# A change to a kernel

A Trainium2 kernel in Tile for eight cores. Each change is traced through the code before it is run; then its result is given, and at the end why.

## The inputs

From the reference program:

~~~python
D_MODEL = 1024
BATCH = 1
SEQ = 1024
DEPTH = 2
RMS_EPS = 1e-5
CONV_WIDTH = 4
MLSTM_HEADS = 4
MLSTM_DH = D_MODEL // (2 * MLSTM_HEADS)
MLSTM_W = MLSTM_HEADS * MLSTM_DH
MLSTM_CHUNK = 64
DIFF_HEADS = 4
DIFF_DH = D_MODEL // (4 * DIFF_HEADS)
DIFF_DV = 2 * DIFF_DH
DIFF_QK_W = DIFF_HEADS * DIFF_DH
DIFF_W = DIFF_HEADS * DIFF_DV
Q_BLOCK = 128
AB_SPLITS = (2 * MLSTM_W, MLSTM_W, MLSTM_W, MLSTM_HEADS, MLSTM_HEADS,
             2 * DIFF_QK_W, 2 * DIFF_QK_W, DIFF_W)
AB_IN = sum(AB_SPLITS)
AB_OUT_IN = MLSTM_W + DIFF_W
SSM_INNER = 2 * D_MODEL
SSM_HEADDIM = 64
SSM_HEADS = SSM_INNER // SSM_HEADDIM
SSM_STATE = 128
SSM_GROUPS = 8
SSM_HPG = SSM_HEADS // SSM_GROUPS
SSM_CONV_CH = SSM_INNER + 2 * SSM_GROUPS * SSM_STATE
SSM_IN = SSM_INNER + SSM_CONV_CH + SSM_HEADS
SSM_CHUNK = 64
D_FF = 4 * D_MODEL
kernel_name = "hybrid_mlstm_diffattn_mamba2"
~~~

The reference program's inputs, by name, type and shape, before any split over the cores:

~~~text
x: bfloat16 [1, 1024, 1024]
norm_mix_g: bfloat16 [2, 1024]
norm_mlp_g: bfloat16 [2, 1024]
ab_w_in: bfloat16 [1, 1024, 3592]
ab_conv_w: bfloat16 [1, 4, 1024]
ab_conv_b: bfloat16 [1, 1024]
ab_i_bias: bfloat16 [1, 4]
ab_f_bias: bfloat16 [1, 4]
ab_mnorm_g: bfloat16 [1, 512]
ab_lam_q1: bfloat16 [1, 64]
ab_lam_k1: bfloat16 [1, 64]
ab_lam_q2: bfloat16 [1, 64]
ab_lam_k2: bfloat16 [1, 64]
ab_dnorm_g: bfloat16 [1, 512]
ab_w_out: bfloat16 [1, 1024, 1024]
ssm_w_in: bfloat16 [1, 1024, 6176]
ssm_conv_w: bfloat16 [1, 4, 4096]
ssm_conv_b: bfloat16 [1, 4096]
ssm_dt_bias: bfloat16 [1, 32]
ssm_a_log: bfloat16 [1, 32]
ssm_d: bfloat16 [1, 32]
ssm_norm_g: bfloat16 [1, 2048]
ssm_w_out: bfloat16 [1, 2048, 1024]
mlp_w1: bfloat16 [2, 1024, 4096]
mlp_w2: bfloat16 [2, 4096, 1024]
final_g: bfloat16 [1024]
~~~

## The kernel

This version passes the check below. Parts that the changes do not touch are left out, as marked.

~~~python
import math
import ml_dtypes
import numpy as np
from concourse import bass, mybir
P = 128
BF = mybir.dt.bfloat16
F32 = mybir.dt.float32
A = mybir.ActivationFunctionType
O = mybir.AluOpType
AX = mybir.AxisListType
D = 1024
HT = 512
EPS = 1e-5
LAM_INIT = 0.8 - 0.6 * math.exp(-0.3 * 0)
# ... lines 15 to 17 left out
LN_SET = "natural_log_exp_and_others"
# ... lines 19 to 21 left out
def _tables():
    i = np.arange(P)
    ident = np.eye(P)
    upper = (i[:, None] <= i[None, :]).astype(np.float64)
# ... lines 26 to 28 left out
    square = np.concatenate([ident, upper, lower_strict, future, ones], axis=1)
    alibi = np.zeros((8, 2, D))
    pos = np.arange(D)
# ... lines 32 to 40 left out
class Net:
    def __init__(self, tc, ins, outs):
        self.tc, self.nc, self.ins, self.out = tc, tc.nc, ins, outs[0]
    def ps(self, dtype=F32, free=512):
        return self.psum.tile([P, free], dtype, name="ps", tag="ps", bufs=self.banks[0])
    def pj(self, dtype=F32, free=512):
        return self.psum.tile([P, free], dtype, name="pj", tag="pj", bufs=self.banks[1])
    def mm(self, out, lhsT, rhs, start, stop):
        return self.nc.tensor.matmul(out, lhsT, rhs, start=start, stop=stop)
    def pn(self):
        return self.psum.tile([P, 512], F32, name="pn", tag="pn", bufs=self.banks[2])
    def banked(self, name, ps, pj, pn=0):
        self.banks = (ps, pj, pn)
        return self.tc.tile_pool(name=name, bufs=1, space=bass.MemoryType.PSUM, reuse_waits="tile")
    def after(self, inst, prev, sync=False):
        if inst is None or prev is None:
# ... lines 57 to 59 left out
        self.tc.add_manual_dep(
            get(inst), get(prev).name, mybir.DependencyInfo(kind, mybir.DependencyReason.DATA),
            reason="issue order")
    def log1p_exp(self, out, x):
        nc = self.nc
        nc.scalar.preload_act_table_set(LN_SET)
        nc.scalar.activation(out, x, A.Exp)
        nc.scalar.activation(out, out, A.Ln, bias=self.one)
    def load_inputs(self):
        nc, ins, cst = self.nc, self.ins, self.cst
# ... lines 70 to 74 left out
        self.gx = self.mx.tile([8, P], BF, name="gx")
        nc.scalar.dma_start(out=self.gx[:], in_=ins["norm_mix_g"][0, :].rearrange("(r c) -> r c", c=P))
        nc.scalar.preload_act_table_set(LN_SET)
        early = self.mx.tile([20, P], BF, name="early")
        self.xa = []
        for i in range(4):
            t = self.wk.tile([P, D], BF, name=f"xa{i}", tag=f"pb{i % 2}", bufs=2)
            nc.sync.dma_start(out=t[:], in_=ins["x"][0, P * i:P * i + P, :])
            self.xa.append(t)
        self.xo = self.mx.tile([P, D], BF, name="xo")
        for half in range(2):
            nc.sync.dma_start(
                out=self.xo[64 * half:64 * half + 64, :],
                in_=ins["x"][0, bass.ds(pid * 64 + HT * half, 64), :],
            )
        self.ident, self.upper, self.lstrict, self.future, self.ones = (
            sq[:, P * j:P * (j + 1)] for j in range(5)
        )
        late = cst.tile([P, P], BF, name="late")
        nc.gpsimd.memset(late[:], 0.0)
        hs = bass.ds(h4 * P, P)
        self.small = small = cst.tile([P, 24], BF, name="small")
        def bcast(eng, c0, src_ap, n):
            eng.dma_start(out=small[:, c0:c0 + n], in_=src_ap.broadcast_to([P, n]))
        wab = self.mx.tile([P, 8, 520], BF, name="wab")
        src = ins["ab_w_in"][0].rearrange("(k p) c -> p k c", p=P)
        base = pid * P + (pid // 4) * 1544
        nc.sync.dma_start(out=wab[:, :, 512:520], in_=src[:, :, 2048:2056])
        nc.sync.dma_start(out=wab[:, :, 384:512], in_=src[:, :, bass.ds(h4 * P + 1536, P)])
        for j in (2, 0, 1):
            nc.sync.dma_start(out=wab[:, :, P * j:P * j + P], in_=src[:, :, bass.ds(base + 512 * j, P)])
        self.wab = wab
        self.wgate = self.mx.tile([P, 8, 2], BF, name="wgate")
        s = nc.sync
        s.dma_start(out=early[R_MQ:R_MQ + 4, :], in_=ins["ab_conv_w"][0, :, hs])
        s.dma_start(out=early[R_MK:R_MK + 4, :], in_=ins["ab_conv_w"][0, :, bass.ds(h4 * P + 512, P)])
        bcast(s, 0, ins["ab_i_bias"][0:1, :], 4)
        bcast(s, 4, ins["ab_f_bias"][0:1, :], 4)
# ... lines 113 to 118 left out
        self.raw = [self.mx.tile([P, 3 + D], BF, name=f"raw{j}") for j in range(2)]
        self.qk = [self.mx.tile([P, D], BF, name=f"qk{j}") for j in range(2)]
        self.QA = [self.qk[0], self.raw[0]]
        self.KA = [self.qk[1], self.raw[1]]
        alibi = nc.inline_tensor(al_np.reshape(16, D), name="tab_alibi")
        for m in range(2):
            s.dma_start(out=self.KA[m][64:66, 0:D], in_=alibi[bass.ds(pid * 2, 2), :])
        lam4 = self.mx.tile([P, 4, 64], BF, name="lam4")
        for j, n in enumerate(("ab_lam_q1", "ab_lam_k1", "ab_lam_q2", "ab_lam_k2")):
            s.dma_start(out=lam4[:, j, :], in_=ins[n][0:1, :].broadcast_to([P, 64]))
# ... lines 129 to 132 left out
    def late_loads(self):
        nc, ins, late, pid, s = self.nc, self.ins, self.late, self.pid, self.nc.sync
# ... lines 135 to 138 left out
        def bcast(c0, src_ap, n):
            self.after(s.dma_start(out=self.small[:, c0:c0 + n], in_=src_ap.broadcast_to([P, n])), g)
# ... lines 141 to 168 left out
    def load_ring(self, src, n, first=0):
        out = []
        for k in range(first, first + n):
            t = self.wpool.tile([P, D], BF, name="wr", tag="wr")
# ... lines 173 to 175 left out
    def prep(self):
        nc, cst, wk = self.nc, self.cst, self.wk
# ... lines 178 to 187 left out
        pw = self.pj()
        for _ in range(6):
            self.mm(pw[:], self.ident, self.one_row[:], True, True)
        pg = self.ps(BF, D)
# ... lines 192 to 194 left out
        self.hs0 = self.mx.tile([P, 8, 64], BF, name="hs0")
        self.h0 = self.ev0
        xs = self.xa + [self.xo]
        st = cst.tile([P, 5, 2], F32, name="st0")
        xns = {}
        def stat(i):
            xn = wk.tile([P, D], BF, name="xn", tag="dT", bufs=2)
            nc.scalar.activation(xn[:], xs[i][:], A.Square, accum_out=st[:, i, 0:1])
            nc.scalar.activation(st[:, i, 1:2], st[:, i, 0:1], A.Ln, scale=1.0 / D, bias=self.eps)
            xns[i] = xn
        def scale(i):
            nc.scalar.activation(st[:, i, 1:2], st[:, i, 1:2], A.Exp, scale=-0.5)
            nc.vector.tensor_scalar(xns[i][:], xs[i][:], st[:, i, 1:2], None, op0=O.mult)
        def turn(i):
            pt = self.ps(BF, D)
            for k in range(8):
                nc.tensor.transpose(pt[:, P * k:P * k + P], xns[i][:, P * k:P * k + P], self.ident)
            p3 = pt[:].rearrange("p (k t) -> p k t", k=8)
            if i < 4:
                h0a = self.ev0[0][:].rearrange("p k r t -> p k (r t)")
                nc.vector.tensor_tensor(h0a[:, :, P * i:P * i + P], p3,
                                        gcol[:].unsqueeze(2).broadcast_to([P, 8, P]), op=O.mult)
            else:
                nc.vector.tensor_tensor(self.hs0[:], p3[:, :, 64:128],
                                        gcol[:].unsqueeze(2).broadcast_to([P, 8, 64]), op=O.mult)
        stat(0)
        scale(0)
        for i in range(1, 5):
            stat(i)
            scale(i)
# ... lines 225 to 230 stand in the diff
        nc.gpsimd.tensor_copy(self.f_ones[:], self.ones)
        self.f_ident = cst.tile([P, P], F32, name="f_ident")
        nc.gpsimd.tensor_copy(self.f_ident[:], self.ident)
        self.f_lstrict = cst.tile([P, P], F32, name="f_lstrict")
        nc.gpsimd.tensor_copy(self.f_lstrict[:], self.lstrict)
        self.ecols = cst.tile([P, 20], F32, name="ecols")
        self.xres = [cst.tile([P, 8, 64], BF, name=f"xr0_{h}") for h in range(2)]
        self.late_loads()
    def early_cols(self):
        nc = self.nc
        pr = self.pj(BF, D)
        nc.tensor.transpose(pr[:, 0:20], self.early[:], self.ident[0:20, 0:20])
        nc.vector.tensor_copy(self.ecols[:], pr[:, 0:20])
        self.scale_w1(0, range(8), nc.gpsimd)
    def own_rows(self):
        nc = self.nc
        px = self.pj(BF, D)
        for k in range(8):
            nc.tensor.transpose(px[:, P * k:P * k + P], self.xo[:, P * k:P * k + P], self.ident)
        p3 = px[:].rearrange("p (k t) -> p k t", k=8)
        for h in range(2):
            nc.scalar.copy(self.xres[h][:], p3[:, :, 64 * h:64 * h + 64])
    def late_prep(self):
        nc = self.nc
        pr = self.ps(BF, D)
        nc.tensor.transpose(pr[:, 0:P], self.late[:], self.ident)
        self.lcols = self.cst.tile([P, P], F32, name="lcols")
        nc.vector.tensor_copy(self.lcols[:], pr[:, 0:P])
    def col(self, r):
        return self.ecols[:, r:r + 1] if r < L0 else self.lcols[:, r - L0:r - L0 + 1]
    def scale_w1(self, l, ks, eng):
        for k in ks:
            eng.tensor_scalar(
                self.w1[l][:, k, :], self.w1[l][:, k, :],
                self.col((R_GM0, R_GM1)[l] + k), None, op0=O.mult)
# ... lines 266 to 279 left out
    def project(self, ev, wt, c0):
        ps = self.pj()
        for k in range(8):
            self.mm(ps[:], wt[:, k, c0:c0 + P], self.rhs(ev, k), k == 0, k == 7)
        return ps
    def mlstm_setup(self):
        nc, pool = self.nc, self.mx
        h4 = self.pid % 4
        nc.vector.tensor_copy(self.wgate[:, :, 0:1], self.wab[:, :, bass.ds(h4 + 512, 1)])
        nc.vector.tensor_copy(self.wgate[:, :, 1:2], self.wab[:, :, bass.ds(h4 + 516, 1)])
        nc.vector.tensor_copy(self.wab[:, :, 512:514], self.wgate[:])
        nc.vector.memset(self.raw[0][:, 0:3], 0.0)
        nc.vector.memset(self.raw[1][:, 0:3], 0.0)
        nc.vector.memset(self.vext[:, :, 128:129], 1.0)
        nc.vector.memset(self.pre[:, 0:1], 0.0)
    def mlstm_setup2(self):
        nc, pool = self.nc, self.mx
# ... lines 297 to 303 left out
    def m_values(self, hf, st, b):
        nc, wk = self.nc, self.wk
        ev = self.h0[hf]
        nb = 4 * hf
        if b == 0:
            st["og", hf] = wk.tile([P, 4, P], F32, name="og", tag="th", bufs=2)
        pv = self.pj()
        for k in range(8):
            self.mm(pv[:, 0:258], ev[:, k, 2 * b:2 * b + 2, :].rearrange("p r t -> p (r t)"),
                    self.wab[:, k, 256:514], k == 0, k == 7)
        nc.vector.tensor_copy(st["G"][:, :, nb + b:nb + b + 1], pv[:, 256:258].unsqueeze(2))
        nc.vector.tensor_copy(self.vext[:, nb + b, 0:128], pv[:, 0:128])
        nc.scalar.copy(st["og", hf][:, b, :], pv[:, 128:256])
    def s8(self, st, name):
        st[name] = self.wk.tile([P, 8], F32, name=name, tag=f"{name}8")
        return st[name]
    def m_gate1(self, st):
        nc = self.nc
        G = st["G"]
        f1 = self.s8(st, "f1")
        nc.vector.tensor_scalar(f1[:], G[:, 1, :], self.gb[:, 1:2], None, op0=O.add)
        na = self.s8(st, "na")
        nc.vector.scalar_tensor_tensor(na[:], f1[:], -1.0, f1[:], op0=O.mult, op1=O.min)
        nc.scalar.activation(na[:], na[:], A.Exp)
        nc.scalar.activation(na[:], na[:], A.Ln, bias=self.one)
        lf = self.s8(st, "lf")
        nc.vector.scalar_tensor_tensor(lf[:], f1[:], 0.0, na[:], op0=O.min, op1=O.subtract)
        nc.vector.tensor_tensor_scan(self.pre[:, 1:9], lf[:], self.zero.broadcast_to([P, 8]),
                                     self.pre[:, 0:1], op0=O.add, op1=O.add)
    def m_gate2(self, st):
        nc, wk = self.nc, self.wk
        pF = self.ps()
        self.mm(pF[:, 0:8], self.f_upper[:], st["lf"][:], True, False)
        self.mm(pF[:, 0:8], self.f_ones[:], self.pre[:, 0:8], False, True)
        F = self.s8(st, "F")
        nc.vector.tensor_copy(F[:], pF[:, 0:8])
        nc.vector.scalar_tensor_tensor(self.u[:], st["G"][:, 0, :], self.gb[:, 0:1], F[:], op0=O.add, op1=O.subtract)
        for hf in range(2):
            st["du", hf] = du = wk.tile([P, 4, P], F32, name="du", tag="du", bufs=2)
            for b in range(4):
                c = 4 * hf + b
                nc.vector.tensor_scalar(du[:, b, :], self.f_ident[:], self.u[:, c:c + 1], None, op0=O.mult)
        nc.vector.tensor_scalar(self.ub[:], self.u[:], LN_SCALE, None, op0=O.add)
    def m_gate3(self, hf, st):
        nc = self.nc
        pU = self.ps()
        self.mm(pU[:], self.f_ones[:], st["du", hf][:].rearrange("p b t -> p (b t)"), True, True)
        init = 0.0 if hf == 0 else self.Mb[0][:, 511:512]
        nc.vector.tensor_tensor_scan(self.Mb[hf][:], pU[:], self.zero.broadcast_to([P, HT]), init,
                                     op0=O.max, op1=O.max)
    def m_diag(self, hf, st):
        nc, wk = self.nc, self.wk
        u = self.u[:, 4 * hf:4 * hf + 4]
        dd = wk.tile([P, 4, P], F32, name="dd", tag="du", bufs=2)
        Mb3 = self.Mb[hf][:].rearrange("p (b t) -> p b t", b=4)
        nc.vector.tensor_tensor(dd[:], Mb3, u.unsqueeze(2).broadcast_to([P, 4, P]), op=O.subtract)
        nc.vector.tensor_scalar(dd[:], dd[:], 0.0, None, op0=O.max)
        st["ed", hf] = ed = wk.tile([P, 4, P], BF, name="ed", tag=f"ed{hf}")
# ... lines 362 to 377 stand in the diff
        nc = self.nc
# ... lines 379 to 385 stand in the diff
        self.nc.scalar.copy(self.raw[qi][:, 3 + t0:3 + t0 + HT], ps[:])
    def m_conv(self, hf, qi):
        nc = self.nc
        t0 = HT * hf
        pc = self.pj()
        for j in range(4):
            self.mm(pc[:], self.mdiag[:, 4 * qi + j, :], self.raw[qi][:, t0 + j:t0 + j + HT], j == 0, False)
        self.mm(pc[:], self.mdiag[:, 8 + qi, :], self.one_row[:], False, True)
# ... lines 394 to 419 stand in the diff
        ss = wk.tile([P, 4], F32, name="ss", tag=f"ss{hf}")
        junk = wk.tile([P, P], BF, name="jk", tag="jk")
        st["m", hf] = m = wk.tile([P, 4], F32, name="m", tag=f"m{hf}")
        den = wk.tile([P, 4], F32, name="den", tag=f"den{hf}")
        for b in range(4):
            dst = pN[b // 2][:, 129 * (b % 2):129 * (b % 2) + 129]
            for j in range(nb + b + 1):
                self.mm(dst, st["PT", hf][j][:, P * b:P * b + P], self.vext[:, j, :], j == 0, j == nb + b)
            if b % 2:
                i = b // 2
                for c in (b - 1, b):
                    nc.scalar.activation(junk[:], pN[i][:, 129 * (c % 2):129 * (c % 2) + 128], A.Square,
# ... lines 432 to 437 stand in the diff
        nc.vector.tensor_tensor(m[:], m[:], ss[:], op=O.add)
    def m_out(self, hf, st):
        nc = self.nc
        m = st["m", hf]
        nc.scalar.activation(m[:], m[:], A.Ln, scale=1.0 / P)
        nc.scalar.activation(m[:], m[:], A.Exp, scale=-0.5)
        hm = self.wk.tile([P, 4, P], BF, name="hm", tag="hm")
        pT = self.ps(BF, D)
        for b in range(4):
            src = st["pN", hf][b // 2][:, 129 * (b % 2):129 * (b % 2) + 128]
            nc.vector.scalar_tensor_tensor(hm[:, b, :], src, m[:, b:b + 1], st["go", hf][:, b, :],
                                           op0=O.mult, op1=O.mult)
        for b in range(4):
            nc.tensor.transpose(pT[:, P * b:P * b + P], hm[:, b, :], self.ident)
        nc.scalar.activation(self.mo[hf][:], pT[:, 0:HT], A.Copy, scale=self.col(R_MG))
    def mlstm_arm(self):
        st = {}
        self.nc.scalar.preload_act_table_set(LN_SET)
        st["G"] = self.wk.tile([P, 2, 8], F32, name="G", tag="G8")
# ... lines 457 to 462 left out
            self.m_values(1, st, b)
        self.m_gate1(st)
        self.m_proj(0, 0)
        self.nc.scalar.preload_act_table_set(EXP_SET)
        self.m_gate2(st)
        self.m_proj(0, 1)
        self.m_sig(0, st)
        self.m_sig(1, st)
        self.m_conv(0, 0)
        self.m_gate3(0, st)
# ... lines 473 to 504 stand in the diff
        nc.vector.tensor_tensor(pr[:, 0, :], self.lam4[:, 0, :], self.lam4[:, 1, :], op=O.mult)
        nc.vector.tensor_tensor(pr[:, 1, :], self.lam4[:, 2, :], self.lam4[:, 3, :], op=O.mult)
        s2 = pool.tile([P, 2], F32, name="lams2")
        nc.vector.tensor_reduce(s2[:], pr[:], axis=AX.X, op=O.add)
        nc.scalar.activation(s2[:], s2[:], A.Exp)
        self.nlam = pool.tile([P, 1], F32, name="nlam")
        nc.vector.tensor_tensor(self.nlam[:], s2[:, 1:2], s2[:, 0:1], op=O.subtract)
        nc.vector.tensor_scalar(self.nlam[:], self.nlam[:], -LAM_INIT, None, op0=O.add)
    def d_proj(self, hf, qi):
        nc = self.nc
        t0 = HT * hf
        dst = (self.QA, self.KA)[qi]
        ps = self.project(self.h0[hf], self.wab, P * qi)
        nc.scalar.copy(dst[0][0:64, t0:t0 + HT], ps[0:64, :])
        nc.vector.tensor_copy(dst[1][0:64, t0:t0 + HT], ps[64:128, :])
    def d_values(self, hf):
        ev = self.h0[hf]
        nb = 4 * hf
        for i in range(2):
            pv = self.pj()
            for b in range(2):
                t = 2 * i + b
                for k in range(8):
                    self.mm(pv[:, P * b:P * b + P], ev[:, k, 2 * t:2 * t + 2, :].rearrange("p r t -> p (r t)"),
                            self.wab[:, k, 256:384], k == 0, k == 7)
# ... lines 530 to 536 stand in the diff
        for c in range(0, nk, HT):
            n = min(HT, nk - c)
            last = c + n == nk
            self.mm(ps[:, c:c + n], self.QA[m][0:66, P * blk:P * blk + P], self.KA[m][0:66, c:c + n], True, not last)
            if last:
                self.mm(ps[:, nk - P:nk], self.ident, self.future, False, True)
# ... lines 543 to 553 stand in the diff
        st["l", blk, m] = l
    def d_coef(self, st, blk):
        nc, wk = self.nc, self.wk
        cc = wk.tile([P, 2], F32, name="cc", tag="cc", bufs=2)
        nc.vector.tensor_tensor(cc[:, 0:1], st["l", blk, 0], self.nlam[:], op=O.mult)
        nc.vector.reciprocal(cc[:, 1:2], st["l", blk, 1])
        st["dg", blk] = dg = wk.tile([P, P], BF, name="dg", tag="dg", bufs=2)
        nc.vector.tensor_scalar(dg[:], self.ident, cc[:, 0:1], cc[:, 1:2], op0=O.mult, op1=O.mult)
    def d_turn(self, st, blk):
        nc, wk = self.nc, self.wk
        nk = (blk + 1) * P
        dT = wk.tile([P, D], BF, name="dT", tag="dT", bufs=2)
        P0, P1, dg = st["P", blk, 0], st["P", blk, 1], st["dg", blk]
        for gi, c in enumerate(range(0, nk, HT)):
            n = min(HT, nk - c)
            pd = self.pj()
            for i in range(n // P):
                sl = slice(c + P * i, c + P * i + P)
                self.mm(pd[:, P * i:P * i + P], P0[:, sl], self.ident, True, False)
                self.mm(pd[:, P * i:P * i + P], P1[:, sl], dg[:], False, True)
            if gi == 0:
                nc.scalar.copy(dT[:, c:c + n], pd[:, 0:n])
            else:
                nc.vector.tensor_copy(dT[:, c:c + n], pd[:, 0:n])
        st["dT", blk] = dT
# ... lines 579 to 594 stand in the diff
        nc.scalar.activation(q[:], q[:], A.Ln, scale=1.0 / P)
# ... lines 596 to 602 stand in the diff
        pT = self.pj(BF, D)
        for b in range(4):
            nc.tensor.transpose(pT[:, P * b:P * b + P], st["hm"][:, b, :], self.ident)
# ... lines 606 to 612 stand in the diff
        V = lambda b: self.d_pv(st, b)
# ... lines 614 to 650 stand in the diff
        self.d_out2(st, 1)
        self.d_out1(st, 0)
        self.d_out2(st, 0)
    def send_mo(self, hf):
        self.send_a2a(self.mo[hf][:].rearrange("p (s f) -> p s f", s=8), self.mrecv[hf][:])
    def mixer0(self):
        tc = self.tc
        nc = self.nc
        mx = self.mx
        self.vext = mx.tile([P, 8, 129], BF, name="vext")
        self.pre = mx.tile([P, 9], F32, name="pre")
        self.u = mx.tile([P, 8], F32, name="u")
        self.ub = mx.tile([P, 8], F32, name="ub")
        self.Mb = [mx.tile([P, HT], F32, name=f"Mb{j}") for j in range(2)]
        with tc.If(self.pid < 4) as c:
# ... lines 666 to 672 stand in the diff
    def out_proj0(self, hf):
        mr = self.mrecv[hf]
        return self.out_proj(hf, self.w_out0, lambda k: mr[:, k, :], 8, self.xres[hf], 0)
    def out_proj(self, hf, w, rhs_k, nk, xin, l):
        nc, act = self.nc, self.act
        ps = self.ps()
        n = 8 * nk
        for d in range(8):
            for k in range(nk):
                self.mm(ps[:, 64 * d:64 * d + 64], w[k][:, P * d:P * d + P], rhs_k(k), k == 0, k == nk - 1)
        p3 = ps[:].rearrange("p (d t) -> p d t", d=8)
        xb = act.tile([P, 8, 64], BF, name=f"xb{l}_{hf}", tag=f"xb{hf}")
        nc.vector.tensor_tensor(xb[:], p3, xin[:], op=O.add)
        self.send_ag(xb, self.ev1[l][hf])
        x1 = act.tile([P, 8, 64], F32, name=f"x1{l}_{hf}", tag=f"x1{hf}")
        nc.vector.tensor_tensor(x1[:], p3, xin[:], op=O.add)
        return x1
    def square(self, x):
        sq = self.act.tile([P, 8, 64], BF, name="sqx", tag="sqx", bufs=2)
        self.nc.scalar.activation(sq[:], x[:], A.Square)
        return sq
    def sumsq(self, sq):
        ps = self.ps()
        for d in range(8):
            self.mm(ps[:, 0:64], self.ones, sq[:, d, :], d == 0, d == 7)
        return ps
    def mlp_s1(self, l, hf):
# ... lines 700 to 702 left out
        for f in range(4):
            ps = self.pj()
            for k in range(8):
                self.mm(ps[:], self.w1[l][:, k, P * f:P * f + P], self.rhs(ev, k), k == 0, k == 7)
            r = act.tile([P, HT], BF, name="rl", tag="rl", bufs=2)
            nc.scalar.activation(r[:], ps[:], A.Relu)
# ... lines 709 to 713 left out
    def mlp_rr(self, sq):
# ... lines 715 to 717 left out
        nc.vector.tensor_scalar(rr[:], pss[:, 0:64], 1.0 / D, EPS, op0=O.mult, op1=O.add)
        nc.vector.reciprocal(rr[:], rr[:])
        return rr
    def mlp_s2(self, l, hf, x1, rr, out):
        nc, act = self.nc, self.act
        ps = self.ps()
        hr = self.hrecv[l][hf]
        for s in range(8):
            for f in range(4):
                for d in range(8):
                    k = 4 * s + f
                    self.mm(ps[:, 64 * d:64 * d + 64], self.w2[l][k][:, P * d:P * d + P],
                            hr[:, s, 64 * f:64 * f + 64], k == 0 and d == 0, k == 31 and d == 7)
# ... lines 731 to 734 left out
        nc.vector.tensor_tensor(x2[:], p3, rr[:].unsqueeze(1).broadcast_to([P, 8, 64]), op=O.mult)
        nc.vector.tensor_tensor(x2[:], x2[:], x1[:], op=O.add)
        out.append(x2)
    def rstd(self, sq):
# ... lines 739 to 741 left out
        nc.scalar.activation(rs[:], pss[:, 0:64], A.Ln, scale=1.0 / D, bias=self.eps)
        nc.scalar.activation(rs[:], rs[:], A.Exp, scale=-0.5)
        return rs
    def send_norm(self, x, sq, hf):
# ... lines 746 to 748 left out
        nc.vector.tensor_tensor(hb[:], x[:], rs[:].unsqueeze(1).broadcast_to([P, 8, 64]), op=O.mult)
        return self.send_ag(hb, self.ev2[hf])
    def ssm_load(self):
        nc, ins, cst, pid = self.nc, self.ins, self.cst, self.pid
# ... lines 753 to 760 left out
    def ssm_setup(self):
        nc, sp = self.nc, self.sp
        for k in range(8):
            nc.vector.tensor_scalar(self.wss[:, k, :], self.wss[:, k, :], self.col(R_GX1 + k), None, op0=O.mult)
        self.sdiag = sp.tile([P, 20, P], BF, name="sdiag")
        for j in range(20):
            nc.vector.tensor_scalar(self.sdiag[:, j, :], self.ident, self.col(R_ST + j), None, op0=O.mult)
        sm = self.small
        self.Aneg = sp.tile([P, 4], F32, name="Aneg")
        nc.scalar.activation(self.Aneg[:], sm[:, 12:16], A.Exp)
        nc.vector.tensor_scalar(self.Aneg[:], self.Aneg[:], -1.0, None, op0=O.mult)
        dc = sp.tile([P, 2], F32, name="dcol")
        for i in range(2):
            nc.vector.tensor_copy(dc[0:64, i:i + 1], sm[0:64, 16 + 2 * i:17 + 2 * i])
            nc.vector.tensor_copy(dc[64:128, i:i + 1], sm[64:128, 17 + 2 * i:18 + 2 * i])
        self.ddiag = sp.tile([P, 2, P], BF, name="ddiag")
        for i in range(2):
            nc.vector.tensor_scalar(self.ddiag[:, i, :], self.ident, dc[:, i:i + 1], 0.5, op0=O.mult, op1=O.mult)
        self.sraw = [sp.tile([P, 3 + HT], BF, name=f"sraw{j}") for j in range(4)]
        for t in self.sraw:
            nc.vector.memset(t[:, 0:3], 0.0)
        self.S = [sp.tile([P, 4, 64], F32, name=f"S{i}") for i in range(2)]
        nc.vector.memset(self.S[0][:], 0.0)
        self.Sb = None
    def ssm_proj(self, hf, st):
# ... lines 786 to 792 left out
        st["ss"] = sk.tile([P, 4], F32, name="sss", tag="sss", bufs=2)
        for c in range(4):
            pz = self.pj()
            for k in range(8):
                self.mm(pz[:, 0:260], ev[:, k, 2 * c:2 * c + 2, :].rearrange("p r t -> p (r t)"),
                        self.wss[:, k, 0:260], k == 0, k == 7)
            nc.scalar.copy(zr[:, c, :], pz[:, 0:256])
            nc.vector.tensor_tensor(dt[:, c, :], pz[:, 256:260], self.small[:, 8:12], op=O.add)
# ... lines 801 to 804 left out
        nc.scalar.activation(na[:], na[:], A.Exp)
        nc.scalar.activation(na[:], na[:], A.Ln, bias=self.one)
        nc.scalar.preload_act_table_set(EXP_SET)
# ... lines 808 to 812 left out
        st.update(dth=dth, dh=dh, dl=dl, ex=ex, dA=dA)
        yield
        def proj(j):
# ... lines 816 to 818 left out
            nc.scalar.copy(self.sraw[j][:, 3:3 + HT], ps[:])
        def silu(dst, src, pre=None):
# ... lines 821 to 825 left out
            nc.scalar.activation(th[:], src, A.Tanh, scale=0.5)
            nc.vector.scalar_tensor_tensor(dst, th[:], 1.0, src, op0=O.add, op1=O.mult)
        def conv(j):
            pc = self.pj()
            for i in range(4):
                self.mm(pc[:], self.sdiag[:, 4 * j + i, :], self.sraw[j][:, i:i + HT], i == 0, False)
            self.mm(pc[:], self.sdiag[:, 16 + j, :], self.one_row[:], False, True)
            silu(xc[j][:], pc[:])
        proj(2)
        nc.vector.scalar_tensor_tensor(dt[:], dt[:], 0.0, na[:], op0=O.max, op1=O.add)
        nc.vector.tensor_tensor(dA[:], dt[:], self.Aneg[:].unsqueeze(1).broadcast_to([P, 4, 4]), op=O.mult)
# ... lines 837 to 844 left out
        self.mm(pe[:, 0:16], self.f_upper[:], dAf, True, True)
        self.mm(pe[:, 16:32], self.f_lstrict[:], dAf, True, True)
        self.mm(pe[:, 32:48], self.f_ones[:], dAf, True, True)
        nc.scalar.activation(ex[:].rearrange("p a c h -> p (a c h)"), pe[:, 0:48], A.Exp)
# ... lines 849 to 865 left out
    def ssm_mask(self, c, st):
        R = self.sk.tile([P, 2, 4, P], BF, name="R", tag="R", bufs=2)
        ub = self.upper.unsqueeze(1).broadcast_to([P, 4, P])
        for i, d in enumerate((st["dh"], st["dl"])):
            self.nc.gpsimd.tensor_tensor(R[:, i], ub, d[:, c, :].unsqueeze(2).broadcast_to([P, 4, P]), op=O.mult)
        st["R", c] = R
    def ssm_seg(self, c, st):
        R = st["R", c]
        pseg = self.ps()
        for i in range(2):
            self.mm(pseg[:], self.lstrict, R[:, i].rearrange("p h t -> p (h t)"), i == 0, i == 1)
        st["dec", c] = dec = self.sk.tile([P, 4, P], BF, name="dec", tag="dec", bufs=4)
        self.nc.scalar.activation(dec[:].rearrange("p h t -> p (h t)"), pseg[:], A.Exp)
    def ssm_chunks(self, hf, st):
        nc, sk = self.nc, self.sk
        xc, zs, ex, dth, so, ss = (st[n] for n in ("xc", "zs", "ex", "dth", "so", "ss"))
        cs = [slice(P * c, P * c + P) for c in range(4)]
        upper4 = self.upper.unsqueeze(1).broadcast_to([P, 4, P])
        px = self.ps(BF, D)
# ... lines 885 to 888 left out
        nc.vector.tensor_tensor(xdt[:], px[:].rearrange("p (h e) -> p h e", h=16),
                                dth[:].rearrange("p c h -> p (c h)").unsqueeze(2).broadcast_to([P, 16, 64]), op=O.mult)
        xs = sk.tile([P, 16, 64], BF, name="xs", tag="xs")
        nc.vector.tensor_tensor(xs[:], xdt[:],
                                ex[:, 1].rearrange("p c h -> p (c h)").unsqueeze(2).broadcast_to([P, 16, 64]), op=O.mult)
        yield
        pcb = self.ps()
        for c in range(4):
            self.mm(pcb[:, cs[c]], xc[2][:, cs[c]], xc[3][:, cs[c]], True, True)
        pxb = self.ps(BF, D)
# ... lines 899 to 901 left out
        nc.scalar.activation(BT[:], pxb[:, 0:HT], A.Copy, scale=0.25)
# ... lines 903 to 908 left out
        for c in range(4):
            if c % 2 == 0:
                pl[c // 2] = self.ps()
            if not (hf == 1 and c == 3):
                self.mm(pl[c // 2][:, 256 * (c % 2):256 * (c % 2) + 256], BT[:, cs[c]],
                        xs[:, 4 * c:4 * c + 4, :].rearrange("p h e -> p (h e)"), True, True)
        PT = []
        for c in range(4):
            t = sk.tile([P, 4, P], BF, name="sPT", tag="sPT", bufs=4)
            nc.vector.tensor_tensor(t[:], cbm[:, c, :].unsqueeze(1).broadcast_to([P, 4, P]), st["dec", c][:], op=O.mult)
            PT.append(t)
        yield
        for c in range(4):
            Sb.append(self.Sb)
            if not (hf == 1 and c == 3):
                src = pl[c // 2][:, 256 * (c % 2):256 * (c % 2) + 256].rearrange("p (h e) -> p h e", h=4)
                old, new = self.S
                for h in range(4):
                    nc.vector.scalar_tensor_tensor(new[:, h, :], old[:, h, :], ex[:, 2, c, h:h + 1], src[:, h, :],
                                                   op0=O.mult, op1=O.add)
                self.S = [new, old]
                self.Sb = sk.tile([P, 4, 64], BF, name="Sb", tag="Sb", bufs=5)
                nc.scalar.copy(self.Sb[:], new[:])
# ... lines 932 to 936 left out
        for q in range(2):
            py = self.ps()
            po = self.ps()
            for c in (2 * q, 2 * q + 1):
                o = 256 * (c % 2)
                for i in range(2):
                    self.mm(py[:, o + P * i:o + P * i + P], xc[i][:, cs[c]], self.ddiag[:, i, :],
                            c % 2 == 0 and i == 0, False)
                for h in range(4):
                    self.mm(py[:, o + 64 * h:o + 64 * h + 64], PT[c][:, h, :], xdt[:, 4 * c + h, :], False,
# ... lines 947 to 949 left out
            first = Sb[2 * q] is None
            for c in (2 * q, 2 * q + 1):
                o = 256 * (c % 2)
                if Sb[c] is not None:
                    self.mm(po[:, o:o + 256], xc[3][:, cs[c]], Sb[c][:].rearrange("p h e -> p (h e)"), True, True)
# ... lines 955 to 957 left out
            nc.vector.tensor_tensor(y[:, h0:8, :], po[:].rearrange("p (h e) -> p h e", h=8)[:, h0:8, :],
                                    e.unsqueeze(2).broadcast_to([P, 8 - h0, 64]), op=O.mult)
            y2 = y[:].rearrange("p h e -> p (h e)")
            c0 = 64 * h0
            nc.vector.tensor_tensor(y2[:, c0:], y2[:, c0:], py[:, c0:], op=O.add)
# ... lines 963 to 967 left out
            for c in (2 * q, 2 * q + 1):
                nc.scalar.activation(jk[:], yz[:, c, :], A.Square, accum_out=ss[:, c:c + 1])
            yield
        q = sk.tile([P, 4], F32, name="sq_", tag="sq_", bufs=2)
        nc.vector.tensor_scalar(q[:], ss[:], 1.0 / 256, 4.0 * EPS, op0=O.mult, op1=O.add)
# ... lines 973 to 977 left out
        pT = self.ps(BF, D)
# ... lines 979 to 981 left out
        for i in range(2):
            src = pT[:, HT * i:HT * i + HT].rearrange("p (s t) -> p s t", s=8)
            nc.scalar.activation(so[:, :, i, :], src, A.Copy, scale=self.col(R_SG + i))
        self.send_a2a(so[:].rearrange("p s i t -> p s (i t)"), self.srecv[hf][:])
    def gained(self, x):
        self.nc.vector.tensor_tensor(
            x[:], x[:], self.lcols[:, R_GF - L0:R_GF - L0 + 8].unsqueeze(2).broadcast_to([P, 8, 64]), op=O.mult)
    def final1(self, hf, x, sq):
        rs = self.rstd(sq)
        yb = self.act.tile([P, 8, 64], BF, name="yfb", tag=f"xb{hf}")
        self.nc.vector.tensor_tensor(yb[:], x[:], rs[:].unsqueeze(1).broadcast_to([P, 8, 64]), op=O.mult)
        return yb
    def final2(self, hf, yb):
        nc, act = self.nc, self.act
        pt = self.ps(BF, D)
        for d in range(8):
            pp = 64 * (d // 4)
            nc.tensor.transpose(pt[pp:pp + 64, P * (d % 4):P * (d % 4) + P], yb[:, d, :], self.ident)
        fs = act.tile([P, HT], BF, name="fs", tag="rl", bufs=2)
        nc.vector.tensor_copy(fs[:], pt[:, 0:HT])
# ... lines 1002 to 1008 left out
    def run(self):
# ... lines 1010 to 1014 left out
        ):
# ... lines 1016 to 1018 left out
            self.evB = [cst.tile([P, 8, 8, 64], BF, name=f"evB{j}") for j in range(2)]
            self.ev0, self.ev2 = self.evA, self.evA
            self.ev1 = [self.evB, self.evB]
# ... lines 1022 to 1026 left out
            shared = self.evA + self.evB + self.mrecv + hrecv + self.srecv
            with tc.collective(replica_groups=GROUPS, shared_outs=[t[:] for t in shared], sems=18) as self.cc:
                with tc.tile_pool(name="act", bufs=1) as self.act:
                    with tc.tile_pool(name="mx", bufs=1) as self.mx, tc.tile_pool(name="wk", bufs=1) as self.wk:
                        with tc.manual_schedule(engines=ENGINES):
                            with self.banked("pp", 5, 3) as self.psum:
# ... lines 1033 to 1035 left out
                    with (
                        tc.tile_pool(name="sp", bufs=1, reuse_waits="tile") as self.sp,
                        tc.tile_pool(name="sk", bufs=1, reuse_waits="tile") as self.sk,
                        self.banked("pb", 4, 4) as self.psum,
                    ):
                        with tc.manual_schedule(engines=ENGINES):
                            self.back()
    def back(self):
        nc = self.nc
        x1 = [self.out_proj0(0), self.out_proj0(1)]
        sq1 = [self.square(x) for x in x1]
        self.ssm_load()
        self.w2[0] += self.load_ring(self.ins["mlp_w2"][0], 8, 24)
        rr = []
        for hf in range(2):
# ... lines 1051 to 1060 stand in the diff
        sq2 = [self.square(x2[0])]
# ... lines 1062 to 1070 stand in the diff
        self.zs2 = self.act.tile([P, 2, 4, 256], BF, name="zs2", tag="hid1")
        self.flip = 0
        sts = [{}, {}]
        def seg(hf, c):
            self.ssm_seg(c, sts[hf])
            if c < 2:
                self.ssm_mask(c + 2, sts[hf])
        for i, _ in enumerate(self.ssm_proj(0, sts[0])):
            if i == 2:
                self.send_norm(x2[1], sq2[1], 1)
            if 6 <= i <= 9:
                seg(0, i - 6)
        nc.scalar.preload_act_table_set(LN_SET)
        pb = self.ssm_proj(1, sts[1])
        ca = self.ssm_chunks(0, sts[0])
        for i, _ in enumerate(pb):
            next(ca, None)
# ... lines 1088 to 1094 left out
        next(cb)
        next(cb)
# ... lines 1097 to 1101 left out
        for _ in range(5):
            next(cb)
        sq3 = [self.square(x3[0])]
        next(cb, None)
        next(cb, None)
        s1 = self.mlp_s1(1, 0)
        next(s1)
        next(s1)
# ... lines 1110 to 1119 left out
        nc.scalar.preload_act_table_set(LN_SET)
# ... lines 1121 to 1135 left out
~~~

## The check

Each version is built for the chip and then run in the instruction-level simulator with its race detector on. The run must end, and the outputs must be finite and agree with the reference within bounds. A version can fail by a data race, a semaphore race, a deadlock, NaN or inf, wrong values, a read of memory that it has not written, or a refusal by the build. The simulator fills memory that was never written with NaN and refuses most reads of bytes that still belong to an earlier tile. Tile gives a tile its slot at its first write; tiles of one tag take their slots in the order in which the code first writes them, while other ready work may be reordered; a deadlock over slots is found when the kernel is built.

## Change 1, to the kernel above

~~~diff
--- before.py
+++ after.py
@@ -225,6 +225,8 @@
             turn(i - 1)
         turn(4)
         self.send_ag(self.hs0, self.ev0[1])
+        for m in range(2):
+            nc.gpsimd.memset(self.QA[m][64:66, 0:D], 1.0)
         self.f_upper = cst.tile([P, P], F32, name="f_upper")
         nc.gpsimd.tensor_copy(self.f_upper[:], self.upper)
         self.f_ones = cst.tile([P, P], F32, name="f_ones")
@@ -362,16 +364,20 @@
         nc.scalar.activation(ed[:], dd[:], A.Exp, scale=-1.0, bias=self.lnsc)
     def m_mask(self, hf, st):
         ed = st["ed", hf]
-        self.nc.vector.tensor_tensor(ed[:], ed[:], self.upper.unsqueeze(1).broadcast_to([P, 4, P]), op=O.mult)
+        self.nc.gpsimd.tensor_tensor(ed[:], ed[:], self.upper.unsqueeze(1).broadcast_to([P, 4, P]), op=O.mult)
+    def m_last(self, hf, st):
+        nc = self.nc
+        if "md" not in st:
+            self.s8(st, "md")
+        md = st["md"]
+        for b in range(4):
+            junk = self.wk.tile([P, P], BF, name="jkf", tag="jkf", bufs=2)
+            nc.vector.scalar_tensor_tensor(junk[:], self.Mb[hf][:, P * b:P * b + P], 1.0, self.f_ident[:],
+                                           op0=O.mult, op1=O.mult, accum_out=md[:, 4 * hf + b:4 * hf + b + 1])
     def m_gate4(self, st):
         nc = self.nc
-        junk = self.wk.tile([P, P], F32, name="jkf", tag="jkf")
-        md = self.s8(st, "md")
-        for b in range(8):
-            nc.vector.scalar_tensor_tensor(junk[:], self.Mb[b // 4][:, P * (b % 4):P * (b % 4) + P], 1.0,
-                                           self.f_ident[:], op0=O.mult, op1=O.mult, accum_out=md[:, b:b + 1])
         ng = self.s8(st, "ng")
-        nc.vector.tensor_tensor(ng[:], st["F"][:], md[:], op=O.add)
+        nc.vector.tensor_tensor(ng[:], st["F"][:], st["md"][:], op=O.add)
         nc.vector.tensor_scalar(ng[:], ng[:], -1.0, 40.0, op0=O.mult, op1=O.min)
         nc.scalar.activation(ng[:], ng[:], A.Exp)
     def m_sig(self, hf, st):
@@ -379,7 +385,7 @@
         og = st["og", hf]
         st["go", hf] = go = self.wk.tile([P, 4, P], BF, name="go", tag=f"go{hf}")
         nc.scalar.activation(og[:], og[:], A.Tanh, scale=0.5)
-        nc.vector.tensor_scalar(go[:], og[:], 0.5, 0.5, op0=O.mult, op1=O.add)
+        nc.gpsimd.tensor_scalar(go[:], og[:], 0.5, 0.5, op0=O.mult, op1=O.add)
     def m_proj(self, hf, qi):
         t0 = HT * hf
         ps = self.project(self.h0[hf], self.wab, P * qi)
@@ -394,26 +400,32 @@
         th = self.wk.tile([P, HT], F32, name="th", tag="th", bufs=2)
         nc.scalar.activation(th[:], pc[:], A.Tanh, scale=0.5)
         nc.vector.scalar_tensor_tensor(self.qk[qi][:, t0:t0 + HT], th[:], 1.0, pc[:], op0=O.add, op1=O.mult)
+    def m_exp(self, hf, st, js):
+        nc, wk = self.nc, self.wk
+        for j in js:
+            e0 = max(j - 4 * hf + 1, 0) * P
+            if e0 == HT:
+                continue
+            E = self.evB[1 - hf][:, j].rearrange("p r t -> p (r t)")
+            nc.scalar.activation(E[:, e0:HT], self.Mb[hf][:, e0:HT], A.Exp, scale=-1.0, bias=self.ub[:, j:j + 1])
+            st["E", hf, j] = E
     def m_score(self, hf, st, j):
         nc, wk = self.nc, self.wk
         t0 = HT * hf
         jb = j - 4 * hf
         c0 = max(jb, 0) * P
         e0 = max(jb + 1, 0) * P
-        E = wk.tile([P, HT], BF, name="E", tag="dT", bufs=2)
-        if e0 < HT:
-            nc.scalar.activation(E[:, e0:HT], self.Mb[hf][:, e0:HT], A.Exp, scale=-1.0, bias=self.ub[:, j:j + 1])
         pS = self.ps()
         self.mm(pS[:, c0:HT], self.qk[1][:, P * j:P * j + P], self.qk[0][:, t0 + c0:t0 + HT], True, True)
         if j % 2 == 0:
             st["ptp"] = wk.tile([P, 2, HT], BF, name="ptp", tag=f"pb{j // 2 % 2}", bufs=2)
         pt = st["ptp"][:, j % 2, :]
+        if e0 < HT:
+            nc.vector.tensor_tensor(pt[:, e0:HT], pS[:, e0:HT], st["E", hf, j][:, e0:HT], op=O.mult)
         if jb >= 0:
             nc.vector.tensor_tensor(pt[:, c0:e0], pS[:, c0:e0], st["ed", hf][:, jb, :], op=O.mult)
-        if e0 < HT:
-            nc.vector.tensor_tensor(pt[:, e0:HT], pS[:, e0:HT], E[:, e0:HT], op=O.mult)
         st.setdefault(("PT", hf), []).append(pt)
-    def m_pv(self, hf, st):
+    def m_pv(self, hf, st, last):
         nc, wk = self.nc, self.wk
         nb = 4 * hf
         st["pN", hf] = pN = [self.pn(), self.pn()]
@@ -432,6 +444,10 @@
                                          accum_out=ss[:, c:c + 1])
                 src = pN[i][:, 0:258].rearrange("p (b c) -> p b c", c=129)[:, :, 128]
                 nc.vector.tensor_copy(den[:, 2 * i:2 * i + 2], src)
+        if last is not None:
+            last(0, st)
+            last(1, st)
+            self.m_gate4(st)
         nc.vector.scalar_tensor_tensor(m[:], den[:], -1.0, den[:], op0=O.mult, op1=O.max)
         nc.vector.tensor_tensor(m[:], m[:], st["ng"][:, nb:nb + 4], op=O.max)
         nc.vector.scalar_tensor_tensor(m[:], m[:], EPS * P, m[:], op0=O.mult, op1=O.mult)
@@ -473,32 +489,30 @@
         self.m_proj(1, 0)
         self.m_conv(0, 1)
         self.m_diag(0, st)
+        self.m_exp(0, st, range(4))
         self.m_gate3(1, st)
         self.m_proj(1, 1)
+        self.m_mask(0, st)
         self.m_conv(1, 0)
-        self.m_mask(0, st)
-        self.own_rows()
+        self.m_diag(1, st)
         self.m_conv(1, 1)
-        self.nc.scalar.preload_act_table_set(LN_SET)
+        self.m_mask(1, st)
         for j in range(4):
             self.m_score(0, st, j)
-        self.m_diag(1, st)
-        for j in range(2):
-            self.m_score(1, st, j)
-        self.m_mask(1, st)
-        self.m_gate4(st)
-        self.m_pv(0, st)
-        for j in range(2, 5):
-            self.m_score(1, st, j)
+        self.m_exp(1, st, range(8))
+        self.nc.scalar.preload_act_table_set(LN_SET)
+        self.m_score(1, st, 0)
+        self.m_score(1, st, 1)
+        self.m_pv(0, st, self.m_last)
+        self.m_score(1, st, 2)
+        self.m_score(1, st, 3)
+        self.own_rows()
+        self.m_score(1, st, 4)
         self.m_out(0, st)
         for j in range(5, 8):
             self.m_score(1, st, j)
-        self.m_pv(1, st)
+        self.m_pv(1, st, None)
         self.m_out(1, st)
-    def diff_setup(self):
-        nc = self.nc
-        for m in range(2):
-            nc.vector.memset(self.QA[m][64:66, 0:D], 1.0)
     def diff_lam(self):
         nc, pool = self.nc, self.mx
         pr = pool.tile([P, 2, 64], F32, name="lampr")
@@ -530,7 +544,7 @@
             self.nc.scalar.copy(self.vext[:, nb + 2 * i:nb + 2 * i + 2, 0:128],
                                 pv[:, 0:256].rearrange("p (b e) -> p b e", b=2))
             yield
-    def d_score(self, st, blk, m):
+    def d_mm(self, st, blk, m):
         nc, wk = self.nc, self.wk
         nk = (blk + 1) * P
         ps = self.psum.tile([P, D], F32, name="sc", tag="sc", bufs=2)
@@ -543,11 +557,17 @@
         nm = wk.tile([P, 1], F32, name="nm", tag="nm", bufs=4)
         nc.vector.tensor_reduce(nm[:], ps[:, 0:nk], axis=AX.X, op=O.max)
         nc.vector.tensor_scalar(nm[:], nm[:], -0.125, None, op0=O.mult)
+        st["sc", blk, m] = ps, nm
+    def d_exp(self, st, blk, m):
+        nc, wk = self.nc, self.wk
+        nk = (blk + 1) * P
+        ps, nm = st["sc", blk, m]
         pb = wk.tile([P, D], BF, name=f"pb{m}", tag=f"pb{m}", bufs=2)
         hf, b = blk // 4, blk % 4
         if ("l0a", hf) not in st:
             st["l0a", hf] = wk.tile([P, 4], F32, name="l0a", tag=f"l0a{hf}")
             st["ss", hf] = wk.tile([P, 4], F32, name="dss", tag=f"dss{hf}")
+            st["hr", hf] = wk.tile([P, 4, P], F32, name="hr", tag="du", bufs=2)
         l = st["l0a", hf][:, b:b + 1] if m == 0 else wk.tile([P, 1], F32, name="l", tag="l", bufs=4)[:]
         nc.scalar.activation(pb[:, 0:nk], ps[:, 0:nk], A.Exp, scale=0.125, bias=nm[:], accum_out=l)
         st["P", blk, m] = pb
@@ -579,16 +599,15 @@
     def d_pv(self, st, blk):
         nc = self.nc
         hf, b = blk // 4, blk % 4
-        if ("pN", hf) not in st:
-            st["pN", hf] = self.pn()
-        pN = st["pN", hf]
+        pN = self.pj()
         for j in range(blk + 1):
-            self.mm(pN[:, P * b:P * b + P], st["dT", blk][:, P * j:P * j + P], self.vext[:, j, 0:128], j == 0, j == blk)
+            self.mm(pN[:, 0:P], st["dT", blk][:, P * j:P * j + P], self.vext[:, j, 0:128], j == 0, j == blk)
         junk = self.wk.tile([P, P], BF, name="jk", tag="jk")
-        nc.scalar.activation(junk[:], pN[:, P * b:P * b + P], A.Square, accum_out=st["ss", hf][:, b:b + 1])
+        nc.scalar.activation(junk[:], pN[:, 0:P], A.Square, accum_out=st["ss", hf][:, b:b + 1])
+        nc.scalar.copy(st["hr", hf][:, b, :], pN[:, 0:P])
     def d_out1(self, st, hf):
         nc, wk = self.nc, self.wk
-        l0a, ss, pN = st["l0a", hf], st["ss", hf], st["pN", hf]
+        l0a, ss, hr = st["l0a", hf], st["ss", hf], st["hr", hf]
         q = wk.tile([P, 4], F32, name="dq", tag=f"dq{hf}")
         nc.vector.scalar_tensor_tensor(q[:], l0a[:], EPS * P, l0a[:], op0=O.mult, op1=O.mult)
         nc.vector.tensor_tensor(q[:], q[:], ss[:], op=O.add)
@@ -596,7 +615,7 @@
         nc.scalar.activation(q[:], q[:], A.Exp, scale=-0.5)
         st["hm"] = hm = wk.tile([P, 4, P], BF, name="hm", tag="hm")
         for b in range(4):
-            nc.vector.tensor_scalar(hm[:, b, :], pN[:, P * b:P * b + P], q[:, b:b + 1], 1.0 - LAM_INIT,
+            nc.vector.tensor_scalar(hm[:, b, :], hr[:, b, :], q[:, b:b + 1], 1.0 - LAM_INIT,
                                     op0=O.mult, op1=O.mult)
     def d_out2(self, st, hf):
         nc = self.nc
@@ -606,7 +625,6 @@
         nc.scalar.activation(self.mo[hf][:], pT[:, 0:HT], A.Copy, scale=self.col(R_DG))
     def diff_arm(self):
         st = {}
-        self.diff_setup()
         va, vb = self.d_values(0), self.d_values(1)
         C = lambda b: self.d_coef(st, b)
         T = lambda b: self.d_turn(st, b)
@@ -614,37 +632,34 @@
         order = [3, 2, 7, 6, 5, 4, 1, 0]
         def step(i, fill=None):
             blk = order[i]
-            self.d_score(st, blk, 0)
+            self.d_mm(st, blk, 0)
+            self.d_exp(st, blk, 0)
             if i > 0:
                 C(order[i - 1])
-            self.d_score(st, blk, 1)
-            if i > 1:
-                V(order[i - 2])
+            self.d_mm(st, blk, 1)
             if fill is not None:
                 fill()
             if i > 0:
                 T(order[i - 1])
+            self.d_exp(st, blk, 1)
+            if i > 1:
+                V(order[i - 2])
         self.d_proj(0, 0)
         self.d_proj(0, 1)
         self.early_cols()
         self.diff_lam()
-        self.d_score(st, 3, 0)
         next(va)
-        next(va)
-        self.d_score(st, 3, 1)
+        step(0, lambda: next(va))
         self.d_proj(1, 0)
         step(1, lambda: self.d_proj(1, 1))
         step(2, lambda: next(vb))
-        next(vb)
-        step(3)
-        self.own_rows()
+        step(3, lambda: next(vb))
         step(4)
-        step(5)
+        step(5, self.own_rows)
         step(6)
-        V(5)
         step(7)
+        C(0)
         self.d_out1(st, 1)
-        C(0)
         V(1)
         T(0)
         V(0)
@@ -666,7 +681,7 @@
             with self.banked("pm", 3, 3, 2) as self.psum:
                 self.mlstm_arm()
         with c.Else():
-            with self.banked("pd", 0, 2, 2) as self.psum:
+            with self.banked("pd", 0, 4, 0) as self.psum:
                 self.diff_arm()
         self.send_mo(0)
         self.send_mo(1)
@@ -1051,10 +1066,13 @@
             for i, _ in enumerate(self.mlp_s1(0, hf)):
                 if i == 1:
                     rr.append(self.mlp_rr(sq1[hf]))
-        self.late_prep()
+                if hf == 1 and i == 1:
+                    self.late_prep()
         self.load_w1(1)
         w_so = self.load_ring(self.ins["ssm_w_out"][0], 16)
         x2 = []
+        self.ssm_setup()
+        self.scale_w1(1, range(8), nc.vector)
         for _ in self.mlp_s2(0, 0, x1[0], rr[0], x2):
             pass
         nc.scalar.preload_act_table_set(LN_SET)
@@ -1062,9 +1080,6 @@
         for i, _ in enumerate(self.mlp_s2(0, 1, x1[1], rr[1], x2)):
             if i == 2:
                 self.send_norm(x2[0], sq2[0], 0)
-                self.ssm_setup()
-            if i == 5:
-                self.scale_w1(1, range(8), nc.vector)
         sq2.append(self.square(x2[1]))
         self.w2[1] = self.load_ring(self.ins["mlp_w2"][1], 32)
         self.zr2 = self.act.tile([P, 2, 4, 256], BF, name="zr2", tag="hid0")
~~~

### Trace

1. Hunks in order:
 - `prep`: gpsimd memsets `QA[m][64:66, 0:D]` (tiles `qk[0]`, `raw[0]`) on all cores.
 - `m_mask` goes to gpsimd. `m_last` is split out of `m_gate4`, with a bf16 `jkf` of two slots and `md`.
 - `m_sig`: `go` is written by gpsimd.
 - `m_exp` writes E into `evB[1 - hf][:, j]`; `m_score` reads it. `m_pv` gains `last`.
 - `mlstm_arm` is reordered and `diff_setup` goes.
 - `d_score` splits into `d_mm` and `d_exp`; `hr` joins tag `du`.
 - `d_pv` uses `pj` and copies to `hr`; `d_out1` reads `hr`.
 - `diff_arm` is reordered; PSUM "pd" becomes 0, 4, 0.
 - `back`: `late_prep`, `ssm_setup` and `scale_w1(1)` move earlier.

2. Memset in `prep`. Does it spoil a value on the mLSTM cores? It puts 1.0 in two rows of `raw[0]` and `qk[0]`. `mlstm_setup` zeroes `raw[0][:, 0:3]`; it also writes `self.vext`, which is created only in `mixer0`, so it runs after `prep` fixes `h0`. `m_proj` then fills columns 3 to 1026 on all partitions, and `m_conv` fills all of `qk[0]`. On the diff cores `d_proj` writes rows 0:64 only, so rows 64:66 keep 1.0 for the 66-row matmul. The different writers are ordered by tile dependencies.

3. Engine legality. `ed`, `upper`, `og` and `go` are all SBUF tiles, so gpsimd never touches PSUM (the Trainium skill's PSUM page forbids that). The `og` tiles share tag `th` with two slots: og0, og1, then the th of `m_conv(0, 0)`, which needs og0 released by the gpsimd `go`. That op needs only the ACT tanh, and nothing printed ahead of it on gpsimd waits for a conv.

4. `m_last` and `m_gate4`. `last(0, st)` allocates `md`, and columns 0..3 are written from `Mb[0]`; `last(1, st)` writes 4..7 from `Mb[1]`, which `m_gate3(1)` filled earlier. Then `ng` reads all eight columns and `m_pv(0)` reads `ng[:, 0:4]`; `m_pv(1, st, None)` reads 4:8. The accumulator `md` stays F32; only the discarded elementwise output became bf16. Even a rounded product would be a small change to a lower bound on a denominator.

5. E contents. View `[P, 8, 64]` flattens to 512 columns. hf 0: j = 0 gives e0 128, j = 1 gives 256, j = 2 gives 384, j = 3 gives 512 and is skipped. hf 1: j 0..3 give 0, j 4 gives 128, j 6 gives 384, j 7 is skipped. `m_score` reads `st["E", hf, j][:, e0:HT]` under the same condition, so each read column was written. The `ub` bias comes from `m_gate2`, and `Mb[1]` from `m_gate3(1)`, both earlier.

6. Can a remote gather land in `evB[0]` while hf 1 still reads E there? `send_ag(xb, self.ev1[0][0])` comes from `out_proj0(0)`, which on a peer needs `mrecv[0]` from this core, hence `send_mo(0)`. `mo[0]` itself is finished before the E reads of j 5 and 6 on hf 1, so data flow through `mo[0]` alone would not protect them. But `send_mo(0)` stands after the conditional block. The same buffer is later refilled as `ev1[1]`, needing the same protection. The body of `send_ag` is left out; the printed place of `send_mo(0)` supports the order.

7. mLSTM slots. `du`: du0, du1, dd0, dd1; dd0 follows `m_gate3(0)`'s read, dd1 now follows `m_gate3(1)`'s. `ptp`: hf 0 takes one slot each of `pb0`, `pb1`; hf 1 j 0 and j 2 take the second ones; j 4 needs the first `pb0`, last read in `m_pv(0)`, which is issued before `m_score(1, st, 4)`; j 6 likewise. `pn`: two for hf 0, released by `m_out(0)`, then two for `m_pv(1)`. Banks 3 + 3 + 2 = 8.

8. Activation tables. Both `m_exp` calls come while `EXP_SET` is selected; the later `Exp` in `m_gate4` and the `Ln`/`Exp` in `m_out` come after `LN_SET`. The skill's ScalarE page has a load put before any activation that needs one.

9. Diff PSUM. `sc` is `[P, 1024]` F32, 4 KiB or two banks, two slots: 4 banks, plus 4 `pj`, totals 8. Does anything still ask for `ps` or `pn` here? `early_cols`, `own_rows`, `d_values`, `d_turn`, `d_pv` and `d_out2` all use `pj`.

10. Diff loop. Step 0: mm(3,0), exp(3,0), mm(3,1), second `va`, exp(3,1). Step 1: mm(2,0) reuses the slot exp(3,0) freed; T(3) follows C(3). Step 2 (blk 7): `d_proj(1, 0)` and `d_proj(1, 1)` have filled the second halves; V(3) needs `vext` 0..3, written by the two `va`. Step 4: V(7) needs `vext` 4..7, and `vb` advanced in steps 2 and 3. `dT` has two slots: T of order[i-1] needs that of order[i-3], read by V in step i-1. `pb0`/`pb1` are freed by T in the previous step. Step 7 gives C(1), T(1), V(4). After it come C(0), `d_out1(1)`, V(1), T(0) in the slot V(4) freed, and V(0).

11. Is a block of `hr` unwritten at `d_out1`? The loop's V covers 3, 2, 7, 6, 5, 4, and the tail 1 and 0. So hf 1 is complete at `d_out1(1)` and hf 0 at `d_out1(0)`. The removed explicit V(5) duplicated step 6, where order[4] is 5. Tag `du` already holds `[P, 4, P]` F32 in two slots, exactly two `hr`.

12. `back`. `mlp_s1` reaches i == 1, since `rr` is appended there for both halves, so `late_prep` runs and `lcols` exists before `ssm_setup` reads `col`. `load_w1(1)` precedes `scale_w1(1)`, and its DMAs are issued before the `w_so` ring, so no ring slot freed by `mlp_s2` stands in front of them in the printed order. `ssm_load` is earlier too. The `load_w1` body is left out.

13. Weighing. No certain fault appears. The riskiest new access is E in `evB[0]` for hf 1, closed by `send_mo(0)` after the conditional. If that failed, a race would be the first symptom; the forecast is a pass.

Verdict before the run: it passes the check (chance of passing: 80 in 100).

### Result

The version passed the check.

## Why change 1 passed

A near version deadlocked:

~~~text
concourse.bass_interp.DeadlockException: Deadlock detected!
Tile EB_674 (needed by I-675, InstActivation from kernel.py::417) is waiting for a slot of tag 'wab' of pool 'mx' (bufs=1); all of that tag's slots are held by wab_156.
Tile ps_741 (needed by I-742, InstMatmult from kernel.py::49) is waiting for a slot of tag 'ps' (without tag= or offset=, a tile's tag is its name) of pool 'pm' (bufs=3); all of that tag's slots are held by ps_683, ps_687, ps_737.
If the tiles on a line above must be live at the same time, raise bufs= for their tag or give some of them another tag.
[cut]
~~~

From that version to this one:

~~~diff
--- before.py
+++ after.py
@@ -97,5 +97,5 @@
         def bcast(eng, c0, src_ap, n):
             eng.dma_start(out=small[:, c0:c0 + n], in_=src_ap.broadcast_to([P, n]))
-        wab = self.mx.tile([P, 8, 520], BF, name="wab", tag="wab")
+        wab = self.mx.tile([P, 8, 520], BF, name="wab")
         src = ins["ab_w_in"][0].rearrange("(k p) c -> p k c", p=P)
         base = pid * P + (pid // 4) * 1544
@@ -407,12 +407,5 @@
             if e0 == HT:
                 continue
-            if hf == 0:
-                if j % 2 == 0:
-                    st["Et"] = wk.tile([P, 2, HT], BF, name="E", tag="dT", bufs=2)
-                E = st["Et"][:, j % 2, :]
-            else:
-                if j == 0:
-                    st["EB"] = self.mx.tile([P, 8, 520], BF, name="EB", tag="wab")
-                E = st["EB"][:, j, 0:HT]
+            E = self.evB[1 - hf][:, j].rearrange("p r t -> p (r t)")
             nc.scalar.activation(E[:, e0:HT], self.Mb[hf][:, e0:HT], A.Exp, scale=-1.0, bias=self.ub[:, j:j + 1])
             st["E", hf, j] = E
~~~

E needs a place that no other tile holds and that is idle while the scores run. `E = self.evB[1 - hf][:, j]` takes it from `evB`, made once in `cst` under names that no other printed tile uses as a tag, so E waits for no earlier tile's release. The columns written by `E[:, e0:HT]` are the ones `m_score` reads.

The near version instead asked, in the `hf == 1` branch, for `EB` with `tag="wab"`. The message shows that request blocked: EB_674 waits while wab_156 holds the only slot (bufs=1). By the rule Tile follows, a slot comes free only after every accessor of the earlier tile. The mLSTM arm's own printed reads of `wab` come before `m_exp(1, st, range(8))`, but `d_proj` and `d_values` read it in the `Else` arm, traced later. The release therefore likely waits for code behind the block that needs `EB`; the message does not name that reader. The ps_741 line is likely a consequence: scores holding `ps` banks wait for E.

The remaining risk is a peer's gather into `evB[0]` during the last E reads. `send_mo(0)` stands after the conditional. The body of `send_ag` is left out, and the pass shows the ordering to the detector only. No chip run is shown. The deciding slot rule comes from Tile and the message.

The trace in hindsight. Step 1 noted that E goes into `evB`, which is what avoids the deadlock, but no step asked about E's slot. Step 6 found the shared `evB` as the risky place and saw that `mo[0]` alone would not protect the reads for j 5 and 6. The recounts agree: e0 of 128, 256, 384 and 512, eight PSUM banks in each arm, and the removed V(5) repeated by step 6 of the loop, since order[4] is 5. Steps 6 and 12 rest on the left-out bodies of `send_ag` and `load_w1`. The run settles their doubts for the simulator only.

To carry over. When scratch data inside one arm of a conditional takes storage from outside it, check whether it requests a slot whose holder the other arm still reads, or reuses an existing tile; for a collective's destination, also find what holds back the peers' writes.
